# A change to a kernel

A Trainium2 kernel in raw Bass. Each change is traced through the code before it is run; then its result is given, and at the end why.

## The inputs

From the reference program:

~~~python
D_MODEL = 1024
BATCH = 1
SEQ = 128
DEPTH = 2
DEC_BATCH = 1
DEC_SEQ = 256
PAST_LEN = 128
GRID_W = 64
N_EVEN = (DEPTH + 1) // 2
N_ODD = DEPTH // 2
CONV_DIM = 512
CONV_K = 3
POOL_WINDOWS = (2, 4, 8, 16)
N_POOL = 4
POOL_DIM = 512
POOL_GROUP = POOL_DIM // N_POOL
EVEN_IN = 3 * CONV_DIM + POOL_DIM
EVEN_MIX = CONV_DIM + POOL_DIM
N_HEADS = 8
QK_NOPE = 128
QK_ROPE = 64
QK_HEAD = QK_NOPE + QK_ROPE
V_DIM = 128
Q_RANK = 384
KV_RANK = 256
ROPE_THETA = 10000.0
Q_BLOCK = 128
FNET_GROUPS = 4
FNET_GROUP_DIM = 64
FNET_DIM = FNET_GROUPS * FNET_GROUP_DIM
ODD_IN = Q_RANK + KV_RANK + QK_ROPE + FNET_DIM
ODD_MIX = N_HEADS * V_DIM + FNET_DIM
D_FF = 2816
N_EXPERTS = 8
TOP_K = 2
D_FF_EXPERT = 1792
ALPHA = (2 * DEPTH) ** 0.25
BETA = (8 * DEPTH) ** -0.25
LN_EPS = 1e-5
RMS_EPS = 1e-6
kernel_name = "hybrid_diffusion_prefix_trunk_step"
~~~

The reference program's inputs, by name, type and shape:

~~~text
x_prompt: float32 [1, 128, 1024]
x_sample: float32 [1, 256, 1024]
cache_ckv: float32 [1, 1, 128, 256]
cache_kpe: float32 [1, 1, 128, 64]
c: float32 [1, 1024]
c_ctx: float32 [1024]
ada_w: float32 [2, 1024, 6144]
ada_b: float32 [2, 6144]
ln_g: float32 [2, 2, 1024]
ln_b: float32 [2, 2, 1024]
ev_w_in: float32 [1, 1024, 2048]
ev_conv_w: float32 [1, 3, 512]
ev_pool_w: float32 [1, 4, 128, 128]
ev_pool_scale: float32 [1, 512]
ev_w_out: float32 [1, 1024, 1024]
ffn_w_gate: float32 [1, 1024, 2816]
ffn_w_up: float32 [1, 1024, 2816]
ffn_w_down: float32 [1, 2816, 1024]
od_w_in: float32 [1, 1024, 960]
od_q_norm: float32 [1, 384]
od_kv_norm: float32 [1, 256]
od_w_q_b: float32 [1, 384, 1536]
od_w_kv_b: float32 [1, 256, 2048]
od_fnet_w: float32 [1, 256, 256]
od_w_out: float32 [1, 1280, 1024]
moe_router: float32 [1, 1024, 8]
moe_w_gate: float32 [1, 8, 1024, 1792]
moe_w_up: float32 [1, 8, 1024, 1792]
moe_w_down: float32 [1, 8, 1792, 1024]
~~~

## The kernel

This version passes the check below. Parts that the changes do not touch are left out, as marked.

~~~python
from contextlib import ExitStack
import numpy as np
import concourse.bass as bass
from concourse import mybir
F32 = mybir.dt.float32
F32R = mybir.dt.float32r
I32 = mybir.dt.int32
ALU = mybir.AluOpType
ACT = mybir.ActivationFunctionType
AX = mybir.AxisListType
P = 128
D = 1024
KD = D // P
SEQ, DEC, PAST = 128, 256, 128
TOK = SEQ + DEC
NG = TOK // P
DEPTH = 2
# ... lines 18 to 24 left out
QR, KVR = 384, 256
# ... lines 26 to 28 left out
NE = 8
# ... lines 30 to 34 left out
SLOT = 6144
PANEL = SLOT // KD
NPANEL = 6 * D // PANEL
# ... lines 38 to 44 left out
    at, out = 0, {}
# ... lines 46 to 91 left out
        at = 0
# ... lines 93 to 103 left out
        n, at = self.n, self.n % RING
# ... lines 105 to 110 left out
class Ring:
    def __init__(self):
        self.landed, self.used, self.units = [0] * 4, [0] * 4, {}
    def unit(self, name, slot, dmas):
        before = self.used[slot]
        self.landed[slot] += 16 * dmas
        self.used[slot] += 1
        self.units[name] = (slot, self.landed[slot], before)
# ... lines 119 to 125 left out
def plan():
    r = Ring()
    for p in range(NPANEL):
        r.unit(("ada", p), p % 4, 1)
    for t in range(4):
# ... lines 131 to 148 stand in the diff
RING = 6
PIECE = 1024
PAIR_DMAS = 3 + 3 + 2 + 2
def build(nc, x_prompt, x_sample, cache_ckv, cache_kpe, c, c_ctx, ada_w, ada_b, ln_g, ln_b, ev_w_in, ev_conv_w,
          ev_pool_w, ev_pool_scale, ev_w_out, ffn_w_gate, ffn_w_up, ffn_w_down, od_w_in, od_q_norm, od_kv_norm,
          od_w_q_b, od_w_kv_b, od_fnet_w, od_w_out, moe_router, moe_w_gate, moe_w_up, moe_w_down,
          base_rows, odd_rows, dft_rows, pool_inv, y_prompt, y_sample, new_ckv, new_kpe):
    ctx = ExitStack()
    with ctx:
# ... lines 158 to 161 left out
        gate_rows = nc.dram_tensor("gate_rows", (DEPTH, 4, D), F32, kind="Internal").ap()
        WR = sb("ring", [P, 4, SLOT])
# ... lines 164 to 169 left out
        GB = sb("gate_rows", [P, 2, D])
        LG = sb("ln_gain", [P, D])
        LB = sb("ln_bias", [P, D])
        T = sb("temp", [P, D])
        CST = sb("constants", [P, BASE_ROWS.shape[1]])
        MT = sb("mod_cols", [P, DEPTH, 6 * KD, 2])
        ROWS = sb("rows", [NROWS, P])
        BROWS = sb("mod_bias_rows", [DEPTH * 6 * KD, P])
        COLS = sb("cols", [P, NROWS])
# ... lines 179 to 181 left out
        GS = sb("gate_stage", [KD, 4, P])
# ... lines 183 to 186 left out
        PS = ctx.enter_context(nc.psum_tensor("ps", [P, 8, 512], F32))
# ... lines 188 to 190 left out
        ident = cst("ident")
# ... lines 192 to 198 left out
        ZW, UW = SEQ + DEC + 4, SEQ + DEC + 32
        UX, UB, Z, UP, ICNT, SA, SBB, CV, MIX, PW = carve(
            4 * TOK, 4 * TOK, 4 * ZW, 4 * UW, 4 * TOK, UW, UW, ZW, 8 * TOK, 4 * P)
        r4 = lambda a, n: a.rearrange("p (a n) -> p a n", a=n)
        UX, UB, Z, UP, ICNT, MIX, PW = (r4(a, n) for a, n in
# ... lines 204 to 210 left out
        (U, KDUP, CK, QHT, CKT, KPT, OC, FNW, GT, AT) = carve(
            NG * ODD_IN, 4 * P, KVR, 3 * TOK, 2 * 512, 512, ODD_ROWS.shape[1], 2 * FD, 2 * TOK, 4992)
        DC = AT[:, 2304:2304 + DFT_ROWS.shape[1]]
        KVN = AT[:, 3600:3600 + KVR]
        U, KDUP, QHT, CKT, FNW, GT = (r4(a, n) for a, n in ((U, NG), (KDUP, 4), (QHT, 3), (CKT, 2), (FNW, 2), (GT, 2)))
# ... lines 216 to 230 left out
        used = [sem(f"used{s}") for s in range(4)]
# ... lines 232 to 251 left out
        ring, ring_before_ff, pair_base = plan()
# ... lines 253 to 259 left out
        E_FIRST = [pieces.take(2) for _ in range(4)]
        e_n, e_landed = pieces.n, list(pieces.landed)
        E_UNIT_LANDED = [32 if (r - e_n) % RING < 4 else 16 for r in range(RING)]
        def stream_piece(base_n, base_landed, per_unit, unit, c):
            at = (base_n + c) % RING
            return unit * RING + (base_n + c), at, unit * per_unit[at] + (base_landed[at] + per_unit[at])
        ff_piece = lambda unit, c: stream_piece(ff_n, ff_landed, FF_UNIT_LANDED, unit, c)
        e_piece = lambda unit, c: stream_piece(e_n, e_landed, E_UNIT_LANDED, unit, c)
# ... lines 268 to 274 stand in the diff
            return (0, 1) if qt == 0 else (1, 4)
        def slot(name):
            return WR[:, ring.units[name][0], :]
        def wait_unit(eng, name):
            sl, land, _ = ring.units[name]
            eng.wait_ge(landed[sl], land)
        def more_items(eng):
            eng.wait_ge(tab_ready, 1)
            return eng.value_load(TAB[0:1, 0:1], min_val=NE - 1, max_val=TABLE - 4)
# ... lines 284 to 286 left out
        def _(sp):
            def free(name):
                sl, _, before = ring.units[name]
                if before:
                    sp.wait_ge(used[sl], before)
            def panel(dst, src, n, k, name):
                sp.dma_start(dst[:, 0:k * n].rearrange("p (k n) -> p k n", k=k),
                             src.rearrange("(k p) n -> p k n", p=P)).then_inc(landed[ring.units[name][0]], 16)
            def load(name, src):
                free(name)
                rows, n = src.shape
                panel(slot(name), src, n, rows // P, name)
            def raw_free(n, more=0):
                if isinstance(n, int) and n < RING:
                    return
                sp.wait_ge(lo_done, n - (RING - 1) + more)
            def gate_up_piece(piece, gate, up, more=0):
# ... lines 304 to 306 left out
                sp.dma_start(dst[:, :, 0:UCOL], gate).then_inc(raw_in[at], 16)
                sp.dma_start(dst[:, :, UCOL:2 * UCOL], up).then_inc(raw_in[at], 16)
            def down_piece(piece, down, free=False):
# ... lines 310 to 312 left out
                sp.dma_start(RAW[:, at, :], down).then_inc(raw_in[at], 16)
# ... lines 314 to 321 left out
            def moe_gate_up(piece, e, u, c, more=0):
                one, rows, cols = bass.ds(e, 1), slice(2 * c * P, (2 * c + 2) * P), slice(u * UCOL, (u + 1) * UCOL)
                gate_up_piece(piece, moe_w_gate[0, one, rows, cols].rearrange("e (k p) n -> p (e k) n", p=P),
                              moe_w_up[0, one, rows, cols].rearrange("e (k p) n -> p (e k) n", p=P), more)
# ... lines 326 to 328 left out
            def moe_item(i, e, e_next):
                for u in range(UNITS_E):
                    for c in range(4):
                        last = u == UNITS_E - 1
                        moe_gate_up(e_piece(i * UNITS_E + u, c), e_next if last else e, 0 if last else u + 1, c,
# ... lines 334 to 336 left out
            def ada(n):
                l, p = divmod(n, NPANEL)
# ... lines 339 to 345 stand in the diff
                    sp.dma_start(X[:, 1:NG, :], x_sample[0].rearrange("(g p) d -> p g d", p=P)).then_inc(x_in, 16)
            for t in range(4):
# ... lines 348 to 358 stand in the diff
                    for c in range(4):
                        ff_gate_up(ff_piece(i * 2 + b, c), i * 2 + (b + 1), c)
                    ff_down(ff_piece(i * 2 + b, 4), i * 2 + b, 1)
# ... lines 362 to 375 stand in the diff
                sp.wait_ge(used[3], i + pair_base[1][3])
                two = bass.ds(i * 2, 2)
                for k in range(3):
                    sp.dma_start(WR[:, 3, 256 * k:256 * (k + 1)].rearrange("p (h c) -> p h c", h=2),
                                 qb[:, k, two, 0:NOPE]).then_inc(landed[3], 16)
                    sp.dma_start(WR[:, 3, 768 + P * k:768 + P * (k + 1)].rearrange("p (h c) -> p h c", h=2),
                                 qb[:, k, two, NOPE:NOPE + ROPE]).then_inc(landed[3], 16)
                for k in range(2):
                    sp.dma_start(WR[:, 3, 1152 + 256 * k:1408 + 256 * k].rearrange("p (h c) -> p h c", h=2),
# ... lines 385 to 390 stand in the diff
                e = sp.value_load(TAB[0:1, bass.ds(j + 2 + TABLE, 1)], min_val=0, max_val=NE - 1)
                e_next = sp.value_load(TAB[0:1, bass.ds(j + 3 + TABLE, 1)], min_val=0, max_val=NE - 1)
                moe_item(j + 1, e, e_next)
            for g in range(NG):
                sp.wait_ge(x_full, 3 * NG + 1) if g == 0 else sp.wait_ge(x_last, g)
                out = y_prompt[0] if g == 0 else y_sample[0, (g - 1) * P:g * P, :]
                sp.dma_start(out, X[:, g, :]).then_inc(out_done, 16)
            sp.wait_ge(out_done, 16 * NG)
            sp.wait_ge(kv_out, 32)
# ... lines 400 to 414 stand in the diff
            def gain_bias(done):
                pool.wait_ge(lnp_in, 48 * (done + 1))
                for g in range(NG if done < 2 * DEPTH - 1 else 1):
                    pool.wait_ge(ln_x, NG * done + g + 1)
                    if done < 2 * DEPTH - 1:
                        pool.wait_ge(xt_t, 2 * NG * (done + 1) + 2 * g + 2)
                    ch(pool.tensor_tensor(X[:, g, :], X[:, g, :], LG[:, :], ALU.mult))
# ... lines 422 to 428 stand in the diff
            for g, win in enumerate(WINDOWS):
                pool.wait_ge(u_act, g + 1)
                src, width, step, bufs = UP[:, g, :], UW, 1, (SA, SBB)
                while step < win:
                    width -= step
                    dst = bufs[0]
                    ch(pool.tensor_tensor(dst[:, 0:width], src[:, 0:width], src[:, step:step + width], ALU.add))
                    src, bufs, step = dst, (bufs[1], bufs[0]), step * 2
# ... lines 437 to 449 left out
            pool.dma_start(KVN, od_kv_norm[0].partition_broadcast(P)).then_inc(kvn_in, 16)
            pool.dma_start(FNW, od_fnet_w[0].rearrange("(k p) n -> p k n", p=P)).then_inc(fnw_in, 16)
# ... lines 452 to 458 stand in the diff
                g, b = divmod(p, 2)
                if p == 0:
                    pool.wait_ge(odu, 2 * NG)
                last = pool.tensor_copy(KDUP[:, g if g == 0 else g + 1, b * ROPE:(b + 1) * ROPE],
                                        U[:, g, QR + KVR:QR + KVR + ROPE])
            last.then_inc(kd_ready, 1)
            pool.wait_ge(odn, 2)
            pool.dma_start(new_ckv[0, 0], U[:, 0, QR:QR + KVR]).then_inc(kv_out, 16)
            pool.dma_start(new_kpe[0, 0], U[:, 0, QR + KVR:QR + KVR + ROPE]).then_inc(kv_out, 16)
            pool.wait_ge(xt_t, 4 * 2 * NG)
# ... lines 469 to 474 stand in the diff
        def _(act):
            act.dma_start(ROWS[19:27, :], c_ctx.rearrange("(t p) -> t p", p=P)).then_inc(rows_in, 16)
# ... lines 477 to 484 left out
            nc.scalar.activation(SC[:, :, :].rearrange("p k c -> p c k"),
                                 COLS[:, 19:35].rearrange("p (c k) -> p c k", c=2), ACT.Silu).then_inc(sc_ready, 1)
# ... lines 487 to 489 left out
            def sqrt_ln(n):
                for g in range(NG):
# ... lines 492 to 498 stand in the diff
                    act.wait_ge(xt_t, 2 * NG * st + q + 1)
                    for b in range(4):
                        k = half * 4 + b
                        last = nc.scalar.activation(HT[:, k, g * P:(g + 1) * P], PS[:, q, b * P:(b + 1) * P], ACT.Identity,
                                                    scale=MT[:, l, (3 * j + 1) * KD + k, cond:cond + 1],
                                                    bias=MT[:, l, 3 * j * KD + k, cond:cond + 1])
                    last.then_inc(ht_a, 1)
            modulate(0)
# ... lines 507 to 516 left out
            for g in range(NPOOL):
                act.wait_ge(pm_ps, g + 1)
                nc.scalar.activation(MIX[:, 4 + g, :], PS[:, 6 + g % 2, 0:TOK], ACT.Identity,
                                     scale=COLS[:, 12 + g:13 + g]).then_inc(mix_pool, 1)
# ... lines 521 to 532 left out
                nc.scalar.copy(HFS[:, b, 0, :], HF).then_inc(fh_hi, 1)
            act.wait_ge(ht_d, 2)
# ... lines 535 to 541 stand in the diff
            ff_hidden(0, 0)
            ff_hidden(1, 1)
# ... lines 544 to 552 left out
            for q in range(2 * NG):
                h, g = divmod(q, NG)
                act.wait_ge(odi_ps, q + 1)
                nc.scalar.copy(U[:, g, h * 480:(h + 1) * 480], PS[:, q, 0:480]).then_inc(odu, 1)
            act.wait_ge(odu, 2 * NG)
# ... lines 558 to 567 left out
            for q in range(6):
                act.wait_ge(odt_ps, q + 1)
# ... lines 570 to 595 left out
            for q in range(2 * NG):
                g, half = divmod(q, 2)
                act.wait_ge(hkt_ps, q + 1)
                nc.scalar.copy(HK[:, g, half * 512:(half + 1) * 512], PS[:, 1 + q, :]).then_inc(hk, 1)
# ... lines 600 to 607 left out
            def item(i, first):
                for u in range(UNITS_E):
# ... lines 610 to 618 left out
                    act.wait_ge(t_ps, v + 1)
                    nc.scalar.copy(EHS[:, 0, :], PS[:, 1, 0:UCOL]).then_inc(eht_hi, 1)
# ... lines 621 to 629 stand in the diff
                item(j + 1, False)
            y_out(more + 1)
            sqrt_ln(11)
        @block.vector
        def _(dve):
# ... lines 635 to 641 left out
            V.tensor_copy(COLS[:, :], PS[:, 0, 0:NROWS]).then_inc(cols_ready, 1)
            ch(V.tensor_copy(BCOLS[:, :], PS[:, 0, NROWS:NROWS + DEPTH * 6 * KD]))
            for l in range(DEPTH):
                for j in range(2):
# ... lines 646 to 652 stand in the diff
                    at = l * 6 * KD + p * k
                    dve.wait_ge(cols_t, n + 1)
                    V.tensor_tensor(MT[:, l, p * k:(p + 1) * k, :], PS[:, 7, 384:384 + 2 * k].rearrange("p (k c) -> p k c", c=2),
                                    BCOLS[:, at:at + k].unsqueeze(2).broadcast_to([P, k, 2]), ALU.add).then_inc(cols_done, 1)
                for n in group:
                    dve.wait_ge(mm_a, n + 1)
                    if n >= 2:
                        dve.wait_ge(cols_t, n - 1)
                    V.tensor_copy(STG[:, n % 2, 0:384], PS[0:2, 6, 0:384]).then_inc(st_a, 1)
                    if n > group[0]:
# ... lines 663 to 687 stand in the diff
                ch(V.reciprocal(r, r))
                ch(V.tensor_tensor(w, v, r, ALU.mult))
                ch(V.tensor_tensor(w, w, r, ALU.mult))
                ch(V.tensor_scalar(w, w, -0.5, 1.5, ALU.mult, ALU.add))
                ch(V.tensor_tensor(r, r, w, ALU.mult))
            def layer_norm(st, n_sd, y_of):
                dve.wait_ge(lnp_in, 48 * (st + 1))
                def residual(g):
                    x = X[:, g, :]
                    y = y_of(g)
                    if st:
                        dve.wait_ge(x_full, NG * (st - 1) + g + 1)
# ... lines 700 to 704 left out
                    V.tensor_scalar(SM[:, 2 * g:2 * g + 1], SM[:, 29 + 2 * g:30 + 2 * g], LN_EPS, None, ALU.add).then_inc(var_ready, 1)
                def normalise(g):
# ... lines 707 to 711 left out
                    if st == 2 * DEPTH - 1 and g:
                        dve.wait_ge(ln_x, NG * st + g + 1)
                        ch(V.tensor_tensor(x, x, LG[:, :], ALU.mult))
                        V.tensor_tensor(x, x, LB[:, :], ALU.add).then_inc(x_last, 1)
# ... lines 716 to 720 left out
            def y_psum(st):
                def y(g):
                    dve.wait_ge(y_ps, NG * st + g + 1)
                    return PS[:, 2 * g:2 * g + 2, :].rearrange("p a n -> p (a n)")
# ... lines 725 to 739 stand in the diff
                for tok, at, n in SEGZ:
                    last = V.tensor_tensor(Z[:, ct, at:at + n], PS[:, ct, tok:tok + n], UX[:, ct, tok:tok + n], ALU.mult)
                last.then_inc(u_dve, 1)
            dve.wait_ge(u_dve, 4)
            for ct in range(4):
                w = ZW - 2
                tap = lambda k: COLS[:, 4 * k + ct:4 * k + ct + 1]
                if ct:
                    dve.wait_ge(mix_conv, ct)
                ch(V.tensor_scalar(CV[:, 0:w], Z[:, ct, 0:w], tap(0), None, ALU.mult))
                ch(V.scalar_tensor_tensor(CV[:, 0:w], Z[:, ct, 1:1 + w], tap(1), CV[:, 0:w], ALU.mult, ALU.add))
                ch(V.scalar_tensor_tensor(CV[:, 0:w], Z[:, ct, 2:2 + w], tap(2), CV[:, 0:w], ALU.mult, ALU.add))
                for tok, at, n in SEGZ:
# ... lines 753 to 760 stand in the diff
                V.tensor_tensor(WS[:, at, 1, :], RAW[:, at, :], WS[:, at, 0, :].bitcast(F32), ALU.subtract)\
                    .then_inc(lo_done, 1)
            def ff_hidden(f, b):
# ... lines 764 to 767 left out
                V.tensor_tensor(HF, SIL, PS[:, 7, 0:TOK], ALU.mult).then_inc(ff_h, 1)
# ... lines 769 to 777 left out
            with dve.Fori(0, FF_ITERS) as i:
                for b in range(2):
                    for c in range(RING):
                        low(ff_piece(i * 2 + b, c))
                    ff_hidden(i * 4 + (2 + 2 * b), 0)
# ... lines 783 to 790 stand in the diff
            for g in range(NG):
                for b in range(FG):
                    at = 6 * (g * FG + b)
                    ch(V.bn_stats(T[:, at:at + 6], U[:, g, f0 + b * FGD:f0 + (b + 1) * FGD]))
                    ch(V.bn_aggr(T[:, 100 + at:102 + at], T[:, at:at + 6]))
            ch(V.tensor_scalar(SM[:, 64:67], SM[:, 40:43], 1.0 / QR, RMS_EPS, ALU.mult, ALU.add))
            ch(V.tensor_scalar(SM[:, 67:70], SM[:, 43:46], 1.0 / KVR, RMS_EPS, ALU.mult, ALU.add))
            V.tensor_scalar(SM[:, 70:82], T[:, 101:101 + 72:6], LN_EPS, None, ALU.add).then_inc(var_ready, 1)
# ... lines 799 to 802 left out
            last.then_inc(odn, 1)
            dve.wait_ge(kvn_in, 16)
            for g in range(NG):
                last = V.scalar_tensor_tensor(U[:, g, QR:QR + KVR], U[:, g, QR:QR + KVR], SM[:, 85 + g:86 + g], KVN,
                                              ALU.mult, ALU.mult)
            last.then_inc(odn, 1)
            for g in range(NG):
                for b in range(FG):
                    j = g * FG + b
                    part = U[:, g, f0 + b * FGD:f0 + (b + 1) * FGD]
# ... lines 813 to 818 stand in the diff
                V.tensor_tensor(x, T[:, 512:768], T[:, 768:1024], ALU.add).then_inc(signal, 1)
# ... lines 820 to 823 left out
            for q in range(4):
                j, seg = divmod(q, 2)
# ... lines 826 to 836 left out
            with dve.Fori(0, NH // 2) as i:
# ... lines 838 to 845 left out
                for cc in range(NC6 + 3):
                    if cc < NC6:
# ... lines 848 to 851 left out
                        V.tensor_scalar(nm, mx, -SCALE, None, ALU.mult).then_inc(nmax, 1)
                    if 1 <= cc <= NC6:
# ... lines 854 to 858 left out
                        V.tensor_scalar(PB[:, b % 2, 0:n], PB[:, b % 2, 0:n], SM[:, 110 + b % 2:111 + b % 2], None,
                                        ALU.mult).then_inc(p_ready, 1)
                    if cc >= 3:
# ... lines 862 to 864 left out
                        V.tensor_copy(HT[:, bass.ds(i * 2 + h, 1), qt * P:(qt + 1) * P],
# ... lines 866 to 871 stand in the diff
            take = lambda: MS[:, next(cut) + 4:][:, 0:24].rearrange("p (g e) -> p g e", g=NG)
            L, EQ, VI, K1, K2, L2, G, G2, M, PMX = (take() for _ in range(10))
# ... lines 874 to 878 left out
            def best(src, m, k):
                ch(V.tensor_reduce(m, src, AX.X, ALU.max))
# ... lines 881 to 885 left out
            ch(V.scalar_tensor_tensor(L2, K1, -1e30, L, ALU.mult, ALU.add))
            best(L2, m2, K2)
            V.tensor_tensor(M, K1, K2, ALU.add).then_inc(m_ready, 1)
# ... lines 889 to 891 left out
            ch(V.tensor_scalar(w1, MS[:, 3:6], 1.0, None, ALU.add))
            ch(V.reciprocal(w1, w1))
            ch(V.tensor_tensor(w2, MS[:, 3:6], w1, ALU.mult))
# ... lines 895 to 903 stand in the diff
                V.tensor_scalar(posa[:, r].rearrange("p e g -> p g e"), PMX, -1.0 - P * r, None, ALU.add)
                last = V.tensor_copy(ga[:, r].rearrange("p e g -> p g e"), G)
            last.then_inc(pos_ready, 1)
            row = lambda at, n: MS[0:1, at:at + n]
# ... lines 908 to 914 stand in the diff
            ch(V.tensor_scalar(IX, IX, -1.0, None, ALU.add))
            cb = CB.rearrange("o (j c) -> o j c", j=TABLE)
            jc = [1, TABLE, 16]
            ch(V.tensor_scalar(TF[:, 0:1], PF[:, 15:16], float(NE - 1), None, ALU.add))
            for b, name in enumerate(("cand_code", "cand_expert")):
                part = TF[:, 1 + TABLE * b:1 + TABLE * (b + 1)]
                ch(V.tensor_tensor(cb, cand("item").unsqueeze(2).broadcast_to(jc), IX.unsqueeze(1).broadcast_to(jc),
                                   ALU.is_equal))
                ch(V.tensor_tensor(cb, cb, cand(name).unsqueeze(1).broadcast_to(jc), ALU.mult))
# ... lines 924 to 952 left out
            def item(i, first, j=0):
# ... lines 954 to 956 left out
                for u in range(UNITS_E):
                    v = i * UNITS_E + u
                    dve.wait_ge(esil, v + 1)
                    V.tensor_tensor(EH, ESIL, PS[:, 0, UCOL:2 * UCOL], ALU.mult).then_inc(eh, 1)
# ... lines 961 to 991 left out
        def _(pe):
            mm, tr = nc.tensor.matmul, nc.tensor.transpose
            pe.wait_ge(cst_in, 16)
            pe.wait_ge(rows_in, 128)
# ... lines 996 to 1002 stand in the diff
                    for k in range(PANEL // P):
                        last = tr(PS[:, 7, 384 + 2 * k:386 + 2 * k], STG[:, n % 2, k * P:(k + 1) * P], ident[0:2, 0:2])
                        if k == 0:
                            release(last, ("ada", n))
                    last.then_inc(cols_t, 1)
                for n in group:
                    w = slot(("ada", n)).rearrange("p (k n) -> p k n", k=KD)
                    wait_unit(pe, ("ada", n))
                    if n:
                        pe.wait_ge(st_a, n)
                    for h in range(2):
                        if h and n > group[0]:
                            pe.wait_ge(cols_done, n)
                        for k in range(KD):
                            if (h, k) == (0, 4) and n > group[0]:
                                turn(n - 1)
# ... lines 1019 to 1035 stand in the diff
            def x_turned(st, after=None):
                for q in range(2 * NG):
                    g, half = divmod(q, 2)
                    if half == 0:
                        pe.wait_ge(ln_x, NG * (st - 1) + g + 1) if st else pe.wait_ge(x_in, 32)
                    for b in range(4):
                        k = half * 4 + b
                        last = tr(PS[:, q, b * P:(b + 1) * P], X[:, g, k * P:(k + 1) * P], ident)
                        if (q, b) == (0, 0) and after:
                            release(last, after)
                    last.then_inc(xt_t, 1)
            def h_ready(st):
# ... lines 1048 to 1055 stand in the diff
                if t % 4 == 0:
                    wait_unit(pe, ("evin", t // 4))
                if t >= 4:
                    pe.wait_ge(u_act, t - 3)
                for k in range(KD):
                    last = mm(PS[:, t % 4, 0:TOK], w[:, k, (t % 4) * P:(t % 4 + 1) * P], HT[:, k, :],
                              start=(k == 0), stop=(k == KD - 1))
                    if t % 4 == 0 and t and k == 0:
                        release(last, ("evin", t // 4 - 1))
                last.then_inc(u_ps, 1)
                if t == 11:
                    pe.wait_ge(pw_in, 16)
                    for g in range(NPOOL):
# ... lines 1069 to 1071 left out
                        mm(PS[:, 6 + g % 2, 0:TOK], PW[:, g, :], PP[:, g, :], start=True, stop=True).then_inc(pm_ps, 1)
            def project_out(units, per, lhs, ready, after=None):
                n = len(units) * per
                for k in range(n):
# ... lines 1076 to 1079 left out
                    for g in range(NG):
                        for h in range(2):
                            last = mm(PS[:, 2 * g + h, :], lhs(k)[:, g * P:(g + 1) * P], w[:, k % per, h * 512:(h + 1) * 512],
                                      start=(k == 0), stop=(k == n - 1))
                            if (k, g, h) == (0, 0, 0) and after:
                                release(last, after)
                        if k == n - 1:
                            last.then_inc(y_ps, 1)
                    if k % per == per - 1 and k < n - 1:
                        release(last, units[k // per])
            def mix_ready(k):
                if k == 0:
                    pe.wait_ge(u_dve, 4)
                    pe.wait_ge(mix_pool, 4)
# ... lines 1094 to 1101 stand in the diff
                first = mm(out, lh, rh, start=start, stop=False)
                mm(out, lh, rl, start=False, stop=False)
                return first, mm(out, ll, rh, start=False, stop=stop)
            def halves(buf, *at):
                return buf[(slice(None), 0) + at], buf[(slice(None), 1) + at]
# ... lines 1107 to 1126 left out
            def ff_down(f, b, piece, start=False, stop=False, after=False):
                pe.wait_ge(fh_lo, f + 1)
                pe.wait_ge(lo_done, piece[0] + 1)
                for g in range(NG):
                    for h in range(2):
                        left = tuple(HFS[:, b, part, g * P:(g + 1) * P] for part in range(2))
                        first, last = product(PS[:, 2 * g + h, :], left, down_w(piece, h), start, stop)
                        if after and (g, h) == (0, 0):
                            first.then_inc(w_used, 1)
                    if stop:
# ... lines 1137 to 1142 stand in the diff
            with pe.Fori(0, FF_ITERS) as i:
                for b in range(2):
                    f = i * 4 + (2 + 2 * b)
                    unit = [ff_piece(i * 2 + b, c) for c in range(RING)]
                    ff_gate_up(f, 0, unit[0:4])
                    ff_down(f - 1, 1, unit[4])
# ... lines 1149 to 1156 stand in the diff
                w = slot(("odin", h))[:, 0:3840].rearrange("p (k n) -> p k n", k=KD)
                if g == 0:
                    wait_unit(pe, ("odin", h))
                for k in range(KD):
                    last = mm(PS[:, q, 0:480], HT[:, k, g * P:(g + 1) * P], w[:, k, :], start=(k == 0), stop=(k == KD - 1))
# ... lines 1162 to 1186 stand in the diff
            pe.wait_ge(odn, 3)
            dl = dft("latent").rearrange("p (k n) -> p k n", k=2)
            f0 = QR + KVR + ROPE
            for j in range(2):
                cols = slice(f0 + j * P, f0 + (j + 1) * P)
                mm(PS[:, 2 * j, 0:256], U[:, 0, cols], dft("prompt"), start=True, stop=True).then_inc(f1_ps, 1)
                for k in range(2):
                    last = mm(PS[:, 2 * j + 1, :], U[:, 1 + k, cols], dl[:, k, :], start=(k == 0), stop=(k == 1))
# ... lines 1195 to 1212 left out
            with pe.Fori(0, NH // 2) as i:
# ... lines 1214 to 1233 left out
                mm(PS[:, 7, 0:DEC], odc("rot"), QP[:, P:3 * P], start=True, stop=True).then_inc(qrot_ps, 1)
                pe.wait_ge(pj_d, i * 4 + 4)
                pe.wait_ge(qp_ready, i + 1)
                for cc in range(NC6 + 2):
                    if cc < NC6:
# ... lines 1239 to 1244 left out
                        if cc == 0:
                            first.then_inc(used[3], 1)
# ... lines 1247 to 1255 left out
                    if cc >= 2:
# ... lines 1257 to 1262 left out
                        for j in range(hi - lo):
                            last = mm(PS[:, 4 + b % 2, 0:P], VV[:, lo + j, h * P:(h + 1) * P], PTB[:, b % 2, j * P:(j + 1) * P],
                                      start=(j == 0), stop=(j == hi - lo - 1))
                        last.then_inc(o_ps, 1)
            def attn_ready(k):
                if k == 0:
# ... lines 1269 to 1275 stand in the diff
            for g in range(NG):
                for k in range(KD):
                    last = mm(PS[:, 0, g * NE:(g + 1) * NE], HT[:, k, g * P:(g + 1) * P], rw[:, k, :],
                              start=(k == 0), stop=(k == KD - 1))
            last.then_inc(lg_ps, 1)
            for q in range(2 * NG):
                g, half = divmod(q, 2)
# ... lines 1283 to 1296 stand in the diff
                pe.wait_ge(mp_ready, i + 1)
                if not (isinstance(i, int) and i == 0):
                    pe.wait_ge(xe_done, i)
                for k in range(KD):
                    for g in range(NG):
                        last = mm(PS[:, 4 + k // 4, (k % 4) * P:(k % 4 + 1) * P], HK[:, g, k * P:(k + 1) * P], PM[:, g, :],
# ... lines 1303 to 1403 left out
~~~

## The check

Each version is built for the chip and then run in the instruction-level simulator with its race detector on. The run must end, and the outputs must be finite and agree with the reference within bounds. A version can fail by a data race, a semaphore race, a deadlock, NaN or inf, wrong values, a read of memory that it has not written, or a refusal by the build. The simulator fills memory that was never written with NaN and refuses most reads of bytes that still belong to an earlier tile. The race detector takes semaphore waits and drains, with what follows from them, as order. Queue order serves between TensorE's matmuls and transposes, except in the row-tile case below; on another engine it does not order a compute instruction's write after an earlier compute instruction's read, whatever the distance. It also counts as data races, when nothing orders them, two engines on one PSUM bank and 32-partition quadrant, reads included; two matmuls from different row tiles of one tiling mode into one bank and quadrant; and two Pool instructions in which different Q7 cores both read or both write the same 16 partitions, the cores being counted from each operand's start partition. A wait on an engine's compute instruction covers its earlier compute instructions. Most reads of SBUF or PSUM bytes last written under another tensor's name are refused, padding included.

## Change 1, to the kernel above

~~~diff
--- before.py
+++ after.py
@@ -131,18 +131,16 @@
         r.unit(("evin", t), t, 1)
     r.unit(("evout", 0), 0, 1)
     r.unit(("evout", 1), 1, 1)
-    for p, s in zip(range(4), (2, 3, 1, 2)):
-        r.unit(("ada", NPANEL + p), s, 1)
+    for n, at in ((8, 2), (9, 3), (10, 1), (11, 2)):
+        r.unit(("ada", n), at, 1)
     before_ff = list(r.used)
-    for p, s in zip(range(4, 8), (1, 2, 3, 1)):
-        r.unit(("ada", NPANEL + p), s, 1)
-    r.unit(("odin", 0), 2, 1)
-    r.unit(("odin", 1), 3, 1)
-    r.unit(("odout", 0), 1, 1)
-    r.unit(("odout", 1), 2, 1)
+    for name, at in ((("ada", 12), 1), (("odin", 0), 2), (("odin", 1), 3), (("ada", 13), 0)):
+        r.unit(name, at, 1)
     pair = (list(r.landed), list(r.used))
     for i in range(NH // 2):
         r.unit(("pair", i), 3, PAIR_DMAS)
+    for name, at in ((("odout", 0), 1), (("odout", 1), 2), (("ada", 15), 3), (("ada", 14), 1)):
+        r.unit(name, at, 1)
     return r, before_ff, pair
 NROWS = 35 + 2 * 4 * KD
 EV_ORDER = (3, 0, 1, 2)
@@ -268,7 +266,9 @@
         ff_used = lambda unit, c: unit * RING + (min(c, 3) + 1 if c < 5 else RING - 1)
         FF_LAST_USED = RING * (UNITS_FF - 1) + 1
         e_used = lambda unit, c: unit * RING + (e_n - RING + c)
-        ADA_GROUPS = (range(0, NPANEL), range(NPANEL, NPANEL + 4), range(NPANEL + 4, 2 * NPANEL))
+        GATES_AT = {7: (0, 1), 11: (2,), 15: (3,)}
+        FOLDS_AT = {7: (1,), 11: (2,), 14: (3,)}
+        MIXER_PANELS = -(-2 * D // PANEL)
         COMBOS = [(h, qt) for h in range(2) for qt in range(NG)]
         NC6 = len(COMBOS)
         def keys(qt):
@@ -339,7 +339,7 @@
                 load(("ada", n), ada_w[l, :, p * PANEL:(p + 1) * PANEL])
             sp.dma_start(CST[:, :], base_rows).then_inc(cst_in, 16)
             sp.wait_ge(rows_in, 128)
-            for n in ADA_GROUPS[0]:
+            for n in range(NPANEL):
                 ada(n)
                 if n == 1:
                     sp.dma_start(X[:, 0, :], x_prompt[0]).then_inc(x_in, 16)
@@ -348,11 +348,13 @@
                 load(("evin", t), ev_w_in[0, :, EV_ORDER[t] * 512:(EV_ORDER[t] + 1) * 512])
             for t in range(2):
                 load(("evout", t), ev_w_out[0, (1 - t) * 512:(2 - t) * 512, :])
-            for n in ADA_GROUPS[1]:
+            for n in (8, 9):
                 ada(n)
             sp.wait_ge(used[0], ring_before_ff[0])
             for c in range(4):
                 ff_gate_up(FF_FIRST[c], 0, c)
+            for n in (10, 11):
+                ada(n)
             ff_down(FF_FIRST[4], 0, 0)
             with sp.Fori(0, FF_ITERS) as i:
                 for b in range(2):
@@ -362,14 +364,10 @@
                     ff_down(ff_piece(i * 2 + b, 5), i * 2 + (b + 1), 0)
             ff_down(FF_LAST, UNITS_FF - 1, 1)
             sp.wait_ge(y_ps, 2 * NG)
-            for n in ADA_GROUPS[2]:
-                ada(n)
+            ada(12)
             for t in range(2):
                 load(("odin", t), od_w_in[0, :, t * 480:(t + 1) * 480])
-            for t in range(2):
-                load(("odout", t), od_w_out[0, t * 640:(t + 1) * 640, :])
-            for c in range(4):
-                moe_gate_up(E_FIRST[c], 0, 0, c)
+            ada(13)
             qb = od_w_q_b[0].rearrange("(k p) (h c) -> p k h c", p=P, h=NH)
             kvb = od_w_kv_b[0].rearrange("(k p) (h c) -> p k h c", p=P, h=NH)
             with sp.Fori(0, NH // 2) as i:
@@ -385,6 +383,13 @@
                                  kvb[:, k, two, 0:NOPE]).then_inc(landed[3], 16)
                     sp.dma_start(WR[:, 3, 1664 + 256 * k:1920 + 256 * k].rearrange("p (h c) -> p h c", h=2),
                                  kvb[:, k, two, NOPE:NOPE + VD]).then_inc(landed[3], 16)
+            for t in range(2):
+                load(("odout", t), od_w_out[0, t * 640:(t + 1) * 640, :])
+            sp.wait_ge(used[0], ring.used[0])
+            for c in range(4):
+                moe_gate_up(E_FIRST[c], 0, 0, c)
+            ada(15)
+            ada(14)
             moe_item(0, 0, 1)
             more = more_items(sp)
             with sp.Fori(0, more) as j:
@@ -400,15 +405,17 @@
         @block.gpsimd
         def _(pool):
             ch = Chain(pool, pool_chain)
-            def store_gates(l):
-                pool.wait_ge(gates_out, l + 1)
-                pool.dma_start(gate_rows[l].rearrange("a (k p) -> k a p", p=P), GS[:, :, :]).then_inc(stored, 16)
+            def store_gate(n):
+                l, j = divmod(n, 2)
+                pool.wait_ge(gates_out, n + 1)
+                pool.dma_start(gate_rows[l, 2 * j:2 * j + 2, :].rearrange("a (k p) -> k a p", p=P),
+                               GS[:, 2 * j:2 * j + 2, :]).then_inc(stored, 16)
             def ln_params(l, j):
                 done = 2 * l + j
                 if done:
                     pool.wait_ge(ln_x, NG * done)
                     pool.wait_ge(x_full, NG * done)
-                pool.wait_ge(stored, 16 * (l + 1))
+                pool.wait_ge(stored, 16 * (done + 1))
                 pool.dma_start(LG[:, :], ln_g[l, j].partition_broadcast(P)).then_inc(lnp_in, 16)
                 pool.dma_start(LB[:, :], ln_b[l, j].partition_broadcast(P)).then_inc(lnp_in, 16)
                 pool.dma_start(GB[:, :, :], gate_rows[l, 2 * j:2 * j + 2, :].partition_broadcast(P)).then_inc(lnp_in, 16)
@@ -422,7 +429,8 @@
                     pool.tensor_tensor(X[:, g, :], X[:, g, :], LB[:, :], ALU.add).then_inc(x_full, 1)
             pool.dma_start(PW, ev_pool_w[0].rearrange("g c d -> c g d")).then_inc(pw_in, 16)
             pool.dma_start(ICNT, pool_inv.partition_broadcast(P)).then_inc(icnt_in, 16)
-            store_gates(0)
+            store_gate(0)
+            store_gate(1)
             ln_params(0, 0)
             pool.wait_ge(icnt_in, 16)
             pool.wait_ge(z_pad, 2)
@@ -452,7 +460,7 @@
             pool.dma_start(CK, cache_ckv[0, 0]).then_inc(cache_in, 16)
             for b in range(2):
                 pool.dma_start(KDUP[:, 1, b * ROPE:(b + 1) * ROPE], cache_kpe[0, 0]).then_inc(cache_in, 16)
-            store_gates(1)
+            store_gate(2)
             gain_bias(1)
             ln_params(1, 0)
             for p in range(2 * NG):
@@ -469,6 +477,7 @@
             pool.dma_start(ROUT.rearrange("p (k e) -> p k e", k=KD),
                            moe_router[0].rearrange("(k p) e -> p k e", p=P)).then_inc(rout_in, 16)
             gain_bias(2)
+            store_gate(3)
             ln_params(1, 1)
             gain_bias(3)
         @block.scalar
@@ -492,7 +501,7 @@
                     sqrt_of(n + g, 2 * g, 1)
             def modulate(st):
                 l, j = divmod(st, 2)
-                act.wait_ge(mt_ready, l + 1)
+                act.wait_ge(mt_ready, st) if st else act.wait_ge(cols_done, MIXER_PANELS)
                 for q in (0, 1, 2, 3, 5):
                     g, half = divmod(q, 2)
                     cond = min(g, 1)
@@ -535,7 +544,8 @@
             act.wait_ge(ht_a, 10)
             for k in range(KD):
                 if k == 0:
-                    act.wait_ge(mm_b, NPANEL + 4)
+                    for at in (1, 2, 3):
+                        act.wait_ge(used[at], ring_before_ff[at])
                 nc.scalar.copy(HX[:, 0, k, :], HT[:, k, :]).then_inc(hx_hi, 1)
             for c in range(5):
                 high(FF_FIRST[c], None)
@@ -621,9 +631,11 @@
                     for c in range(2, RING):
                         high(e_piece(v, c), e_used(v, c))
             more = more_items(act)
-            act.wait_ge(y_ps, 3 * NG)
+            for at in (1, 2):
+                act.wait_ge(used[at], ring.used[at])
             for c in range(4):
                 high(E_FIRST[c], None)
+            act.wait_ge(used[3], ring.used[3])
             dispatched(0)
             item(0, True)
             with act.Fori(0, more) as j:
@@ -646,7 +658,7 @@
                     at = (6 * l + 3 * j + 1) * KD
                     last = V.tensor_scalar(BCOLS[:, at:at + KD], BCOLS[:, at:at + KD], 1.0, None, ALU.add)
             ch(last)
-            def ada(group):
+            def ada(group, between={}):
                 def cols(n):
                     l, p = divmod(n, NPANEL)
                     k = PANEL // P
@@ -663,25 +675,25 @@
                         cols(n - 1)
                     dve.wait_ge(mm_b, n + 1)
                     V.tensor_copy(STG[:, n % 2, 384:768], PS[0:2, 7, 0:384]).then_inc(st_b, 1)
+                    if n in between:
+                        between[n]()
                 cols(group[-1])
-                l, p = divmod(group[-1], NPANEL)
-                if p == NPANEL - 1:
-                    dve.wait_ge(gates_t, l + 1)
-                    V.tensor_copy(GS[:, :, :], PS[0:KD, 6, :].rearrange("k (a p) -> k a p", a=4)).then_inc(gates_out, 1)
+                for n in GATES_AT.get(group[-1], ()):
+                    a = slice(2 * (n % 2), 2 * (n % 2) + 2)
+                    dve.wait_ge(gates_t, GATES_AT[group[-1]][-1] + 1)
+                    if n >= 2:
+                        dve.wait_ge(stored, 16 * (n - 1))
+                    V.tensor_copy(GS[:, a, :], PS[0:KD, 6, 256 * (n % 2):256 * (n % 2) + 256].rearrange("k (a p) -> k a p", a=2))\
+                        .then_inc(gates_out, 1)
+                for st in FOLDS_AT.get(group[-1], ()):
+                    l, j = divmod(st, 2)
                     dve.wait_ge(cols_done, group[-1] + 1)
-                    for j in range(2):
-                        done = 2 * l + j
-                        if done:
-                            lg, lb = (COLS[:, at + (done - 1) * KD:at + done * KD].unsqueeze(2).broadcast_to([P, KD, 2])
-                                      for at in (35, 67))
-                            shift, scale = (MT[:, l, (3 * j + i) * KD:(3 * j + i + 1) * KD, :] for i in range(2))
-                            tmp = T[:, 0:2 * KD].rearrange("p (k c) -> p k c", c=2)
-                            ch(V.tensor_tensor(tmp, scale, lb, ALU.mult))
-                            ch(V.tensor_tensor(shift, shift, tmp, ALU.add))
-                            last = V.tensor_tensor(scale, scale, lg, ALU.mult)
-                            if j == 0:
-                                ch(last)
-                    last.then_inc(mt_ready, 1)
+                    lg, lb = (COLS[:, at + (st - 1) * KD:at + st * KD].unsqueeze(2).broadcast_to([P, KD, 2]) for at in (35, 67))
+                    shift, scale = (MT[:, l, (3 * j + i) * KD:(3 * j + i + 1) * KD, :] for i in range(2))
+                    tmp = T[:, 0:2 * KD].rearrange("p (k c) -> p k c", c=2)
+                    ch(V.tensor_tensor(tmp, scale, lb, ALU.mult))
+                    ch(V.tensor_tensor(shift, shift, tmp, ALU.add))
+                    V.tensor_tensor(scale, scale, lg, ALU.mult).then_inc(mt_ready, 1)
             def rsqrt(n, at, count):
                 v, r, w = SM[:, at:at + count], SM[:, at + count:at + 2 * count], SM[:, 112:112 + count]
                 dve.wait_ge(sd_ready, n)
@@ -725,15 +737,14 @@
                 return y
             def modulate(st):
                 l, j = divmod(st, 2)
-                dve.wait_ge(mt_ready, l + 1)
+                dve.wait_ge(mt_ready, st) if st else dve.wait_ge(cols_done, MIXER_PANELS)
                 dve.wait_ge(xt_t, 2 * NG * st + 5)
                 for k in range(4):
                     last = V.tensor_scalar(HT[:, k, 2 * P:3 * P], PS[:, 4, k * P:(k + 1) * P],
                                            MT[:, l, (3 * j + 1) * KD + k, 1:2], MT[:, l, 3 * j * KD + k, 1:2],
                                            ALU.mult, ALU.add)
                 last.then_inc(ht_d, 1)
-            ada(ADA_GROUPS[0])
-            modulate(0)
+            ada(range(NPANEL), {3: lambda: modulate(0)})
             for ct in range(4):
                 dve.wait_ge(u_ps, 12 + ct + 1)
                 dve.wait_ge(u_act, 12)
@@ -753,8 +764,7 @@
                     last = V.tensor_tensor(MIX[:, ct, tok:tok + n], CV[:, at - 1:at - 1 + n], UB[:, ct, tok:tok + n], ALU.mult)
                 last.then_inc(mix_conv, 1)
             layer_norm(0, 1, y_psum(0))
-            modulate(1)
-            ada(ADA_GROUPS[1])
+            ada(range(8, 12), {8: lambda: modulate(1)})
             def low(piece):
                 n, at, _ = piece
                 dve.wait_ge(hi_done, n + 1)
@@ -783,8 +793,8 @@
                     ff_hidden(i * 4 + (3 + 2 * b), 1)
             low(FF_LAST)
             layer_norm(1, 4, y_psum(1))
-            ada(ADA_GROUPS[2])
             modulate(2)
+            ada([12])
             dve.wait_ge(odu, 2 * NG)
             f0 = QR + KVR + ROPE
             dve.wait_ge(ssq, 1)
@@ -813,6 +823,7 @@
                     last = V.tensor_scalar(part, part, T[:, 100 + 6 * j:101 + 6 * j], SM[:, 88 + j:89 + j],
                                            ALU.subtract, ALU.mult)
             last.then_inc(odn, 1)
+            ada([13])
             def rope(x, ps, signal):
                 ch(V.tensor_tensor(T[:, 512:768], x, odc("cos"), ALU.mult))
                 ch(V.tensor_tensor(T[:, 768:1024], ps, odc("sin"), ALU.mult))
@@ -866,6 +877,7 @@
                                       PS[:, 4 + b % 2:5 + b % 2, 0:P]).then_inc(o_ready, 1)
             ch.n = base + per * (NH // 2)
             layer_norm(2, 8, y_psum(2))
+            ada([14])
             modulate(3)
             b3 = lambda a: a.unsqueeze(2).broadcast_to([P, NG, NE])
             cut = iter(range(8, 900, 24))
@@ -895,9 +907,10 @@
             ch(V.tensor_tensor(G, K1, b3(w1), ALU.mult))
             ch(V.tensor_tensor(G2, K2, b3(w2), ALU.mult))
             ch(V.tensor_tensor(G, G, G2, ALU.add))
+            ada([15])
             dve.wait_ge(m_ready, 1)
             dve.wait_ge(pos_ps, 1)
-            ch(V.scalar_tensor_tensor(PMX, PS[:, 7, 0:24].rearrange("p (g e) -> p g e", g=NG), 1.0, M, ALU.add, ALU.mult))
+            ch(V.scalar_tensor_tensor(PMX, PS[:, 0, 0:24].rearrange("p (g e) -> p g e", g=NG), 1.0, M, ALU.add, ALU.mult))
             posa = POSA.rearrange("p (r e g) -> p r e g", r=3, e=NE)
             ga = GA.rearrange("p (r e g) -> p r e g", r=3, e=NE)
             for r in range(3):
@@ -908,7 +921,7 @@
             EX, PF, IX, CB, TF = row(320, 16), row(336, 16), row(352, 16), row(370, 256), row(640, 33)
             cand = lambda name: cst(name, 1)
             for r in range(2):
-                ch(V.tensor_scalar(EX.rearrange("o (e r) -> o e r", r=2)[:, :, r], PS[0:1, 7, 24:32], float(P * (r + 1)), None,
+                ch(V.tensor_scalar(EX.rearrange("o (e r) -> o e r", r=2)[:, :, r], PS[0:1, 0, 24:32], float(P * (r + 1)), None,
                                    ALU.is_gt))
             ch(V.tensor_tensor_scan(PF, cst("ones", 1)[:, 0:16], EX, 0.0, ALU.mult, ALU.add))
             ch(V.scalar_tensor_tensor(IX, PF, float(NE), EX, ALU.add, ALU.mult))
@@ -996,7 +1009,7 @@
             nb = DEPTH * 6 * KD
             tr(PS[:, 0, NROWS:NROWS + nb], BROWS[:, :], ident[0:nb, 0:nb])
             tr(PS[:, 0, 0:NROWS], ROWS[:, :], ident[0:NROWS, 0:NROWS]).then_inc(rows_t, 1)
-            def ada(group, after=None):
+            def ada(group, after=None, between={}):
                 def turn(n):
                     pe.wait_ge(st_a, n + 1)
                     pe.wait_ge(st_b, n + 1)
@@ -1019,17 +1032,17 @@
                             last = mm(PS[0:2, 6 + h, 0:384], SC[:, k, :], w[:, k, h * 384:(h + 1) * 384],
                                       start=(k == 0), stop=(k == KD - 1))
                             if (n, h, k) == (group[0], 0, 0) and after:
-                                last.then_inc(used[after[0]], 1)
+                                release(last, after)
                         last.then_inc((mm_a, mm_b)[h], 1)
+                    if n in between:
+                        between[n]()
                 turn(group[-1])
                 pe.wait_ge(cols_done, group[-1] + 1)
-                l, p = divmod(group[-1], NPANEL)
-                if p == NPANEL - 1:
-                    pe.wait_ge(st_a, group[-1] + 1)
-                    for j in range(2):
-                        for cond in range(2):
-                            at = (2 * j + cond) * P
-                            last = tr(PS[0:KD, 6, at:at + P], MT[:, l, (3 * j + 2) * KD:(3 * j + 3) * KD, cond], ident)
+                for n in GATES_AT.get(group[-1], ()):
+                    l, j = divmod(n, 2)
+                    for cond in range(2):
+                        at = (2 * j + cond) * P
+                        last = tr(PS[0:KD, 6, at:at + P], MT[:, l, (3 * j + 2) * KD:(3 * j + 3) * KD, cond], ident)
                     last.then_inc(gates_t, 1)
             def release(ins, name):
                 ins.then_inc(used[ring.units[name][0]], 1)
@@ -1048,8 +1061,7 @@
                 pe.wait_ge(ht_a, 5 * (st + 1))
                 pe.wait_ge(ht_d, st + 1)
             pe.wait_ge(sc_ready, 1)
-            ada(ADA_GROUPS[0])
-            x_turned(0)
+            ada(range(NPANEL), between={3: lambda: x_turned(0)})
             h_ready(0)
             for t in range(16):
                 w = slot(("evin", t // 4))[:, 0:4096].rearrange("p (k n) -> p k n", k=KD)
@@ -1094,8 +1106,7 @@
                 if k >= 4:
                     pe.wait_ge(mix_conv, k - 3)
             project_out([("evout", 0), ("evout", 1)], 4, lambda k: MIX[:, (k + 4) % 8, :], mix_ready, ("evin", 3))
-            x_turned(1, ("evout", 1))
-            ada(ADA_GROUPS[1])
+            ada(range(8, 12), ("evout", 1), {8: lambda: x_turned(1)})
             h_ready(1)
             def product(out, left, right, start, stop):
                 (lh, ll), (rh, rl) = left, right
@@ -1137,6 +1148,7 @@
                         last.then_inc(y_ps, 1)
                 if not stop:
                     last.then_inc(w_used, 1)
+            pe.wait_ge(gates_out, 3)
             ff_gate_up(0, 0, FF_FIRST[0:4])
             ff_gate_up(1, 1, FF_FIRST[0:4])
             ff_down(0, 0, FF_FIRST[4], start=True, after=True)
@@ -1149,8 +1161,8 @@
                     ff_gate_up(f + 1, 1, unit[0:4])
                     ff_down(f, 0, unit[5], after=True)
             ff_down(NF - 1, 1, FF_LAST, stop=True)
-            ada(ADA_GROUPS[2])
             x_turned(2)
+            ada([12])
             h_ready(2)
             for q in range(2 * NG):
                 h, g = divmod(q, NG)
@@ -1162,25 +1174,25 @@
                     if (q, k) == (NG, 0):
                         release(last, ("odin", 0))
                 last.then_inc(odi_ps, 1)
-            pe.wait_ge(odu, 2 * NG)
-            pe.wait_ge(odn, 1)
-            for q in range(3):
-                for g in range(NG):
-                    last = tr(PS[:, q, g * P:(g + 1) * P], U[:, g, q * P:(q + 1) * P], ident)
-                    if (q, g) == (0, 0):
-                        release(last, ("odin", 1))
+            def latents_turned():
+                pe.wait_ge(odu, 2 * NG)
+                pe.wait_ge(odn, 1)
+                for q in range(3):
+                    for g in range(NG):
+                        last = tr(PS[:, q, g * P:(g + 1) * P], U[:, g, q * P:(q + 1) * P], ident)
+                    last.then_inc(odt_ps, 1)
+                pe.wait_ge(cache_in, 48)
+                pe.wait_ge(odn, 2)
+                for q in range(2):
+                    for kg in range(4):
+                        src = CK[:, q * P:(q + 1) * P] if kg == 1 else U[:, max(kg - 1, 0), QR + q * P:QR + (q + 1) * P]
+                        last = tr(PS[:, 3 + q, kg * P:(kg + 1) * P], src, ident)
+                    last.then_inc(odt_ps, 1)
+                pe.wait_ge(kd_ready, 1)
+                for kg in range(4):
+                    last = tr(PS[:, 5, kg * P:(kg + 1) * P], KDUP[:, kg, :], ident)
                 last.then_inc(odt_ps, 1)
-            pe.wait_ge(cache_in, 48)
-            pe.wait_ge(odn, 2)
-            for q in range(2):
-                for kg in range(4):
-                    src = CK[:, q * P:(q + 1) * P] if kg == 1 else U[:, max(kg - 1, 0), QR + q * P:QR + (q + 1) * P]
-                    last = tr(PS[:, 3 + q, kg * P:(kg + 1) * P], src, ident)
-                last.then_inc(odt_ps, 1)
-            pe.wait_ge(kd_ready, 1)
-            for kg in range(4):
-                last = tr(PS[:, 5, kg * P:(kg + 1) * P], KDUP[:, kg, :], ident)
-            last.then_inc(odt_ps, 1)
+            ada([13], ("odin", 1), {13: latents_turned})
             pe.wait_ge(oddc_in, 32)
             pe.wait_ge(odt_a, 6)
             mm(PS[:, 6, 0:DEC], odc("rot"), KPT[:, 2 * P:4 * P], start=True, stop=True).then_inc(rot_ps, 1)
@@ -1269,7 +1281,7 @@
                     pe.wait_ge(o_ready, NC6 * NH // 2 + 1)
                     pe.wait_ge(gt, 1)
             project_out([("odout", 0), ("odout", 1)], 5, lambda k: HT[:, k, :] if k < 8 else GT[:, k - 8, :], attn_ready)
-            x_turned(3, ("odout", 1))
+            ada([14], ("odout", 1), {14: lambda: x_turned(3)})
             h_ready(3)
             pe.wait_ge(rout_in, 16)
             rw = ROUT.rearrange("p (k e) -> p k e", k=KD)
@@ -1283,14 +1295,16 @@
                 for b in range(4):
                     last = tr(PS[:, 1 + q, b * P:(b + 1) * P], HT[:, half * 4 + b, g * P:(g + 1) * P], ident)
                 last.then_inc(hkt_ps, 1)
+            pe.wait_ge(hk, 2 * NG)
+            ada([15])
             pe.wait_ge(m_ready, 1)
             mask = MS[:, 8 + 4 + 8 * 24:8 + 4 + 9 * 24].rearrange("p (g e) -> p g e", g=NG)
             for g in range(NG + 1):
                 for b in range(min(g + 1, NG)):
                     m = cst("before") if b == g else cst("ones")
-                    last = mm(PS[:, 7, g * NE:(g + 1) * NE], m, mask[:, b, :], start=(b == 0), stop=(b == min(g, NG - 1)))
+                    last = mm(PS[:, 0, g * NE:(g + 1) * NE], m, mask[:, b, :], start=(b == 0), stop=(b == min(g, NG - 1)))
             last.then_inc(pos_ps, 1)
-            pe.wait_ge(hk, 2 * NG)
+            pe.wait_ge(gates_out, 4)
             pe.wait_ge(pos_ready, 1)
             more = more_items(pe)
             def dispatch(i):
~~~

### Trace

1. Hunks in order.
 - `plan()`: ring slots for panels 8 to 15, odin and odout; odout and panels 14, 15 come after the pairs.
 - Tables: `GATES_AT`, `FOLDS_AT`, `MIXER_PANELS` replace `ADA_GROUPS`.
 - SP: panels 10, 11 go after the first FF pieces, 13 after odin, 15 and 14 after `E_FIRST`.
 - Pool: `store_gates(l)` becomes `store_gate(n)`, two rows per DMA; `ln_params` waits `16 * (done + 1)` on `stored`.
 - ACT: `modulate` waits `cols_done` or `mt_ready >= st`; waits on `used` before HX and WS.
 - DVE: `ada` gains `between`, partial GS copies and folds; mask positions move from bank 7 to bank 0.
 - PE: `ada` interleaves `x_turned` and `latents_turned`; gate transposes go in halves of bank 6.

2. Ring counts. PANEL = 6144/8 = 768, so NPANEL = 8. Before FF: slot 0 holds ada0, ada4, evin0, evout0 (4); slot 1 ada1, ada5, evin1, evout1, ada10 (5); slot 2 ada2, ada6, evin2, ada8, ada11 (5); slot 3 ada3, ada7, evin3, ada9 (4). Could SP stall on ada10? It needs `used[1] >= 4`, whose last increment is evout1, released on the first matmul of ada8, and ada8 is loaded earlier. ada11 needs `used[2] >= 4`, from `turn(8)`, which runs inside panel 9, also already loaded. This closes.

3. Late panels. ada12 (slot 1, before 5) and ada13 (slot 0, before 4) load after `sp.wait_ge(y_ps, 2 * NG)`, when FF has consumed its weights. odout0 needs `used[1] >= 6` from panel 12's turn. ada15 waits for the four pair increments on slot 3. ada14 waits for odout0's release inside `project_out`, before PE needs ada14. `E_FIRST` raw loads wait `used[0] >= 5`, panel 13's release. ACT waits for final `used[1]`, `used[2]` before its WS writes. No cycle appears.

4. Early transposition. With `{3: ...}`, DVE reaches `modulate(0)` after `cols(2)`, so `cols_done` is 3. MIXER_PANELS = ceil(2048/768) = 3, covering columns 0 to 2303, all shift and scale of stage 0. PE's `x_turned(0)` needs `x_in >= 32`: both X loads are in the `n == 1` branch of SP, so neither waits for a panel behind the interleave. Closed.

5. Folds and gates. Stage 1 needs columns 3072 to 5119, complete at panel 7; stage 2, layer 1 columns 0 to 2047, complete at 11; stage 3, up to 5119, complete at panel 14 (up to 5375). Gate 2 needs up to 3071, complete at panel 11; gate 3 at panel 15. `gates_t` reaches 2 after panel 7, and DVE waits for 2. All right.

6. Bank 6 after the first gates. Does anything order DVE's GS copy before PE's pool matmuls into bank 6, now that `modulate(0)` precedes it? Pool waits `gates_out >= 2` in `store_gate(1)` before its window additions, which feed the pooled operand. The exact PE wait is in a left-out line; no fault is asserted. Later, `pe.wait_ge(gates_out, 3)` and `pe.wait_ge(gates_out, 4)` guard bank 6 explicitly.

7. The store semaphore. Pool now runs:
 `store_gate(0)`
 `store_gate(1)`
 `ln_params(0, 0)`
 Each store does `pool.wait_ge(gates_out, n + 1)` and then a `dma_start` ending `.then_inc(stored, 16)`. Between the two DMAs the only wait is `gates_out >= 2`, which DVE meets with its second GS copy; that copy, for n = 1, skips `dve.wait_ge(stored, ...)` because of `if n >= 2`. So both DMAs may be in flight, raising `stored` towards 32.
 `ln_params(0, 0)` then has done = 0 and waits `pool.wait_ge(stored, 16)`. Which increments meet it? Either store 0's sixteen, store 1's sixteen, or a mixture.

8. Does one queue order the two? The Trainium skill's DMA page says completion is not FIFO per issuing engine, and that with two DMAs in flight on one semaphore the later one's engine increments can fill the earlier one's count; one semaphore per in-flight slot is its rule. Hence 16 does not show that store 0 has landed. What follows is `pool.dma_start(GB[:, :, :], gate_rows[l, 2 * j:2 * j + 2, :]...)`, reading rows 0 and 1 of layer 0, exactly store 0's destination in DRAM.

9. Could another wait cover it? The LG and LB DMAs stand between, but they signal `lnp_in` and nothing waits on it before GB's issue. `gates_out` shows the GS copies only. So the wait at 16 is genuinely ambiguous. Before the change a layer's gates went out in one DMA and layer 1's came much later, so 16 meant one thing.

10. Other `stored` waits. DVE's n = 2 copy waits 16 before overwriting GS rows 0 and 1, the same value in form. `ln_params(0, 1)` waits 32 and store 2 waits `gates_out >= 3`; 48 and 64 are totals of everything issued so far. Those totals are sound. n = 3 on DVE waits 32, with store 2 possibly in flight in form, though by then `layer_norm(2)` on DVE has waited `lnp_in` of `ln_params(1, 0)`, which followed `stored >= 48`.

11. Remaining places. Panel 13: PE's matmuls come first, then `latents_turned`, which needs `odn` 1 and 2 and `kd_ready`; DVE signals all its `odn` before `ada([13])`, so no cycle. Panel 14: DVE finishes `layer_norm(2)` before `ada([14])`, and PE's interleaved `x_turned(3)` waits only `ln_x`. Panel 15: PE first waits `hk`, DVE has already signalled `m_ready`. Bank 0 for positions: the logits there were read before `m_ready`, and later bank-0 work follows `tab_ready` through `more_items(pe)`, after DVE's EX reads. These close.

12. Weighing. Only the `stored >= 16` wait is left open, and it is met very early, in the first layer's parameter load. Its nature is a wait that two unordered DMAs' increments can meet; the stale GB read is its consequence. The forecast is a semaphore race at `ln_params(0, 0)`.

Verdict before the run: it fails with a semaphore race (chance of passing: 12 in 100).

### Result

The version failed with a semaphore race.

~~~text
SemaphoreRace: Pool (I-880) waits for semaphore $111 stored >= 16, which can be met by Pool (I-876) (incremented it to 16) and also by Pool (I-878) (incremented it to 32): on hardware the wait may pass after either.
~~~

## Trying a fix

Steps 7 to 9 found this: I-876 and I-878 are the DMAs of `store_gate(0)` and `store_gate(1)`, and I-880 is the `stored` wait for 16. Waiting for `16 * n` inside `store_gate` orders every store, so DVE's waits at 16 and 32 are mended too.

~~~diff
--- before.py
+++ after.py
@@ -409,4 +409,6 @@
                 l, j = divmod(n, 2)
                 pool.wait_ge(gates_out, n + 1)
+                if n:
+                    pool.wait_ge(stored, 16 * n)
                 pool.dma_start(gate_rows[l, 2 * j:2 * j + 2, :].rearrange("a (k p) -> k a p", p=P),
                                GS[:, 2 * j:2 * j + 2, :]).then_inc(stored, 16)
~~~

Store n is now issued only after all sixteen increments of each earlier store, so a wait at 16, 32 or 48 has one possible meaning, on Pool and on DVE. Each added wait needs only stores already issued, so it closes no cycle, and all totals stay. The remaining risk is a fault that the first one hid, in the interleaved panels, the slot reuse or the left-out lines. Chance of passing: 77 in 100.

The patched version passed the check.

The run confirms that ordering the stores removes the race; the patched version was not run on a chip. The patch cures the fault and gives up the overlap of stores 0 and 1. The cause's "DVE's waits at 16 and 32 are mended too" is wrong: neither was open, since DVE had first waited in `layer_norm` for `lnp_in` of DMAs that Pool issued after those stores. Store 2 likely followed Pool's wait for 32 in `ln_params(0, 1)`, whose call is left out, so the added wait for n = 2 likely repeats order already present. The one for n = 3 does repeat it, because `ln_params(1, 0)` stands before `store_gate(3)` and has waited for 48.

## Why change 1 failed

A wait for at least a count is sound if any increment that it did not count is ordered after the wait, or after the increments that it counted. Store 1's increments were ordered after neither. The Trainium skill's DMA page agrees: two DMAs in flight on one semaphore can fill each other's count. Before the change, one DMA per layer protected these lines. A chip could therefore load stale gate rows (not run).

The trace in hindsight. Steps 7 to 9 decided it and reached the true cause. Step 5 is wrong twice: stage 1 "complete at panel 7" should be panel 6, which ends at column 5375, and layer 1's columns to 2047 "complete at 11" should be panel 10; folding later is harmless. In the patched version store 1 is issued after store 0's sixteen increments, so 16 is sound on both engines. Step 6 rests on a left-out PE wait, and step 11 partly on left-out logit reads and `tab_ready` lines. The patched version settles those doubts for the simulator only.

To carry over. When a change splits one DMA into several on the same semaphore, recheck every wait on it: an amount below their total that a later DMA's increments can help to meet does not prove that the first DMA landed. It does so where the later increments are ordered after the wait, or after the increments that it counts.
